# A change to a kernel

A Trainium2 kernel in Tile. Each change is traced through the code before it is run; then its result is given, and at the end why.

## The inputs

From the reference program:

~~~python
D_MODEL = 1024
BATCH = 1
SEQ = 512
DEPTH = 2
HEAD_DIM = 64
ATTN_GROUPS = ((128, 1), (512, 4), (2048, 16))
N_GROUPS = len(ATTN_GROUPS)
HEADS_PER_GROUP = 6
N_ATTN_HEADS = N_GROUPS * HEADS_PER_GROUP
ATTN_WIDTH = N_ATTN_HEADS * HEAD_DIM
ATTN_OUT_WIDTH = HEADS_PER_GROUP * HEAD_DIM
NUM_BUCKETS = 32
MAX_DISTANCE = 2048
RET_HEADS = 4
RET_QK_DIM = 256
RET_V_DIM = 2 * RET_QK_DIM
RET_QK_WIDTH = RET_HEADS * RET_QK_DIM
RET_V_WIDTH = RET_HEADS * RET_V_DIM
RET_CHUNK = 128
ROPE_BASE = 10000.0
D_FF = -(-8 * D_MODEL // (3 * 256)) * 256
ALPHA = (2 * DEPTH) ** 0.25
BETA = (8 * DEPTH) ** -0.25
LN_EPS = 1e-5
GN_EPS = 1e-5
SPLIT_SIZES = (ATTN_WIDTH, ATTN_WIDTH, ATTN_WIDTH,
               RET_QK_WIDTH, RET_QK_WIDTH, RET_V_WIDTH, RET_V_WIDTH,
               D_MODEL, D_MODEL)
IN_COLS = sum(SPLIT_SIZES)
SPLIT_POINTS = tuple(int(v) for v in np.cumsum(SPLIT_SIZES)[:-1])
kernel_name = "hybrid_dilated_attn_retention_deepnorm"
def setup_inputs(seed: int = 0) -> dict:
    key = jax.random.key(seed)
    ks = jax.random.split(key, 14)
    f32 = jnp.float32
    def nrm(k, shape, scale):
        return jax.random.normal(k, shape, f32) * scale
    return {
        "x": nrm(ks[0], (BATCH, SEQ, D_MODEL), 1.0),
        "rel_bias": nrm(ks[1], (NUM_BUCKETS, N_ATTN_HEADS), 0.2),
        "w_in": nrm(ks[2], (DEPTH, D_MODEL, IN_COLS), D_MODEL ** -0.5),
        "b_in": nrm(ks[3], (DEPTH, IN_COLS), 0.02),
        "w_attn_proj": nrm(ks[4], (DEPTH, ATTN_OUT_WIDTH, D_MODEL), BETA * ATTN_OUT_WIDTH ** -0.5),
        "w_ret_proj": nrm(ks[5], (DEPTH, RET_V_WIDTH, D_MODEL), BETA * RET_V_WIDTH ** -0.5),
        "w_out": nrm(ks[6], (DEPTH, D_MODEL, D_MODEL), BETA * D_MODEL ** -0.5),
        "ln1_g": 1.0 + nrm(ks[7], (DEPTH, D_MODEL), 0.02),
        "ln1_b": nrm(ks[8], (DEPTH, D_MODEL), 0.02),
        "w_ffn_gate": nrm(ks[9], (DEPTH, D_MODEL, D_FF), D_MODEL ** -0.5),
        "w_ffn_up": nrm(ks[10], (DEPTH, D_MODEL, D_FF), D_MODEL ** -0.5),
        "w_ffn_down": nrm(ks[11], (DEPTH, D_FF, D_MODEL), BETA * D_FF ** -0.5),
        "ln2_g": 1.0 + nrm(ks[12], (DEPTH, D_MODEL), 0.02),
        "ln2_b": nrm(ks[13], (DEPTH, D_MODEL), 0.02),
    }
def setup_inputs(seed=0):
    import zlib
    import numpy as np
    out = dict(_drawn_inputs(seed))
    spreads = {}
    factors = {'rel_bias': 8.0, 'b_in': 8.0}
    for name, (base, spread) in spreads.items():
        noise = np.random.default_rng([zlib.crc32(name.encode()), seed]).standard_normal(out[name].shape)
        drawn = base * np.exp(spread * noise) if base else spread * noise
        out[name] = __import__('jax').numpy.asarray(drawn.astype(out[name].dtype))
    for name, factor in factors.items():
        out[name] = (out[name] * factor).astype(out[name].dtype)
    return out
~~~

## The kernel

This version passes the check below. Parts that the changes do not touch are left out, as marked.

~~~python
import math
from collections import deque
from contextlib import ExitStack
import numpy as np
import concourse.bass as bass
import concourse.tile as tile
from concourse import mybir
from concourse._compat import with_exitstack
F32 = mybir.dt.float32
F32R = mybir.dt.float32r
AF = mybir.ActivationFunctionType
ALU = mybir.AluOpType
PSUM = bass.MemoryType.PSUM
DRAM = bass.MemoryType.DRAM
P = 128
S = 512
D = 1024
KD = D // P
NI = S // P
DEPTH = 2
HD = 64
HPG = 6
NG = 3
GW = HPG * HD
AW = NG * GW
NB = 32
# ... lines 27 to 29 left out
RV = 512
FF = 2816
COLS = 11648
C_QA, C_KA, C_VA = 0, AW, 2 * AW
# ... lines 34 to 46 left out
def hybrid_kernel(ctx, tc, x, rel_bias, w_in, b_in, w_attn_proj, w_ret_proj, w_out,
# ... lines 48 to 51 left out
    keep = ctx.enter_context(tc.tile_pool(name="keep", bufs=1))
    xop = ctx.enter_context(tc.tile_pool(name="xop", bufs=1))
    rawp = ctx.enter_context(tc.tile_pool(name="rawp", bufs=10))
# ... lines 55 to 61 stand in the diff
    mhalf = keep.tile([P, 1], F32, name="mhalf")
    dve.memset(mhalf, -0.5)
    def mm(ps, a, b, start, stop):
        pe.matmul(ps, lhsT=a, rhs=b, start=start, stop=stop, skip_group_check=True)
# ... lines 66 to 71 left out
    def hilo(src, hi, lo):
        act.copy(out=hi, in_=src)
        dve.tensor_tensor(out=lo, in0=src, in1=hi.bitcast(F32), op=ALU.subtract)
    def raw(name="raw"):
        return rawp.tile([P, 1024], F32, tag="raw", name=name)
    def work(name):
# ... lines 78 to 87 stand in the diff
        t = sm.tile([P, 1], F32, tag="rt", name="rt")
        dve.tensor_scalar(ve, var, EPS, None, op0=ALU.add)
        pool.tensor_tensor(out=y, in0=ve, in1=mhalf, op=ALU.pow)
# ... lines 91 to 94 left out
    side, rate, credit = deque(), [1.0], [0.0]
# ... lines 96 to 101 left out
    def pace(us):
        rate[0], credit[0] = len(side) / us, 0.0
    def drain():
        while side:
# ... lines 106 to 113 stand in the diff
    def operand_tiles():
        return {n: xop.tile([P, 2, 4, 256], F32R, tag=n, name="xo") for n in ANAMES}
    def a_operands(blk, xo, nk=4):
        def put(n, src):
            hilo(src, xo[n][:, 0, :nk], xo[n][:, 1, :nk])
        put("A11", blk["A11"])
        put("A12", blk["A12"])
        s = raw("sch").rearrange("p (k t) -> p k t", k=4)[:, :nk]
        dve.tensor_tensor(out=s, in0=blk["A21"], in1=blk["A22"], op=ALU.subtract)
        put("S1", s)
        dve.tensor_tensor(out=s, in0=s, in1=blk["A11"], op=ALU.subtract)
        put("S2", s)
        dve.tensor_tensor(out=s, in0=s, in1=blk["A12"], op=ALU.add)
        put("S4", s)
        dve.tensor_tensor(out=blk["A21"], in0=blk["A11"], in1=blk["A21"], op=ALU.subtract)
# ... lines 129 to 168 stand in the diff
                ps[c] = psum("ps")
            a = xo[an]
            for q in range(np_):
                for k in range(4):
# ... lines 173 to 184 stand in the diff
            for a in range(2):
                if i in FIRST:
                    ps[c, a] = psum("ps")[:, :n]
                ts_ = slice(a * P, (a + 1) * P)
                for j, ((h, l), k) in enumerate(ks):
                    p_ = ps[c, a]
                    mm(p_, a_[:, 0, j, ts_], h[:, k], i in FIRST and j == 0, False)
# ... lines 192 to 198 stand in the diff
            pass
    def staggered(groups, n=3):
        groups = list(groups)
        for g in groups[:n]:
            next(g)
            next(g)
        for g in groups:
            run(g)
    def block_src(w, k0, nk, c1, c2, n):
        def src(b, u, r):
            half = sum(nk)
            k = k0 + (half if b[1] == "2" else 0) + sum(nk[:u])
            c = c1 if b[2] == "1" else c2
            return [(r, w[:, k:k + nk[u], c:c + n])]
# ... lines 213 to 251 stand in the diff
    y_d = drp.tile([RH * NI * P, S], F32, name="y_d")
    g_d = drp.tile([2, KD * P, S], F32, name="g_d")
    spill = drp.tile([S, D], F32, name="spill")
    def bias_vectors():
        tab = sm.tile([NB + 1, NG * HPG], F32, tag="tab", name="tab", bufs=1)
        dve.memset(tab[NB:NB + 1], NEG)
        pool.dma_start(tab[:NB], rel_bias)
        hots = [work("hot") for _ in range(NG)]
        parts = ((0, 0, L0), (1, L0, L1), (2, L0 + L1, L1))
        for g, o, n in parts:
            pool.dma_start(hots[g][:NB + 1, :n], c_hot[:, o:o + n])
        def one(g, o, n):
            hot = hots[g]
            px = psum()
            mm(px[:HPG, :n], tab[:, g * HPG:(g + 1) * HPG], hot[:NB + 1, :n], True, True)
            bv = work("bv")
            dve.tensor_copy(bv[:HPG, :n], px[:HPG, :n])
            pool.dma_start(bias_d[:, o:o + n], bv[:HPG, :n])
        ops = [lambda a=a: one(*a) for a in parts]
        return ops + [lambda: pool.dma_start(bias_r, bias_d.rearrange("h n -> (h n)").partition_broadcast(P))]
    bflat = bias_r[:]
    def toeplitz(h, off, n):
# ... lines 274 to 280 stand in the diff
        def scores(i, od):
            tk = slice(i * P, (i + 1) * P)
            pxs = [psum() for _ in range(2)]
# ... lines 284 to 292 left out
            s = wk.tile([P, 2, 2 * P], F32, tag="w2", name="s")
# ... lines 294 to 300 left out
        def turn(i, od):
            pxs, s, j0 = wrk[i, od]
            sT = wk.tile([P, 2, 2 * P], F32, tag="w2", name="sT")
            for hh, px in enumerate(pxs):
                for j in range(j0, 2):
                    pe.transpose(px[:, (2 + j) * P:(3 + j) * P], s[:, hh, j * P:(j + 1) * P], ident)
                act.copy(out=sT[:, hh, j0 * P:], in_=px[:, (2 + j0) * P:])
            wrk[i, od] = (pxs, sT, j0)
        def values(i, od):
# ... lines 310 to 316 stand in the diff
        fa = sm.tile([P, 2, NI, 2], F32, tag="fa", name="fa", bufs=2)
        mb = sm.tile([P, NI, 4], F32, tag="mb", name="mb", bufs=2)
        wb = sm.tile([P, NI, 2], F32, tag="wb", name="wb", bufs=2)
# ... lines 320 to 356 left out
        ops = []
        order = ((0, scores), (2, values), (1, turn)) if hp < 2 else ((1, turn), (0, scores), (1, values))
        for t in range(len(blocks) + 2):
            for lag, f in order:
                if 0 <= t - lag < len(blocks):
                    ops.append(lambda f=f, b=blocks[t - lag]: f(*b))
                elif t >= len(blocks):
                    ops.append(nothing)
            if t == 0:
                ops += [nothing] * 2
# ... lines 367 to 386 stand in the diff
        def plus(o_, i_, b):
            act.activation(out=o_, in_=i_, func=AF.Identity, bias=b)
        heads = [{} for _ in range(RH)]
        lay = ExitStack()
        yap = lay.enter_context(tc.tile_pool(name="yap", bufs=1))
        yaT = yap.tile([P, NG, S], F32, name="yaT")
# ... lines 393 to 397 left out
        def slot(name="op", dt=F32R):
            return opp.tile([P, 2, S], dt, tag="op", name=name)
        def rotary(h):
            cq, ck = C_QR + h * RQ, C_KR + h * RQ
            def src(b, u, r):
                k = 4 if b[1] == "2" else 0
                t = P if b[2] == "2" else 0
                v = r.rearrange("p k (q c) -> p k q c", q=2)
                return [(v[:, :, j], w_l[:, k:k + 4, c + t:c + t + P]) for j, c in enumerate((cq, ck))]
# ... lines 407 to 427 left out
            for j in range(2):
# ... lines 429 to 437 left out
                for t in (t1, t3):
                    o_ = slot("rot")
                    hilo(t, o_[:, 0], o_[:, 1])
# ... lines 441 to 470 stand in the diff
            def left(i, t):
                vr[i] = slot("vr")
                hilo(t, vr[i][:, 0], vr[i][:, 1])
            def gate(i, t):
                if i // 2 not in pairs:
# ... lines 476 to 492 stand in the diff
                px = psum()
                for _ in range(WARM):
# ... lines 495 to 519 stand in the diff
                    b = aw.tile([P, 2, 2 * P], F32, tag="bias", name="bias")
                    pool.dma_start(b[:, 0], toeplitz(h, 0, 2 * P))
                    pool.dma_start(b[:, 1, :P], toeplitz(h, L0, P))
                    pool.dma_start(b[:, 1, P:], toeplitz(h, L0 + L1, P))
# ... lines 524 to 535 stand in the diff
            load_bias(0)
            qk = {}
            pairs = [(hp, g) for hp in range(HPG // 2) for g in range(NG)]
            def qk_group(ts):
                n = len(ts)
                cols = [g * GW + hp * P for hp, g in ts]
                def src(b, u, r):
                    k = 4 if b[1] == "2" else 0
                    c0 = C_KA if b[2] == "2" else C_QA
                    v = r.rearrange("p k (q c) -> p k q c", q=n)
                    return [(v[:, :, j], w_l[:, k:k + 4, c0 + c:c0 + c + P]) for j, c in enumerate(cols)]
# ... lines 547 to 583 left out
            done = 0
            for n, (lo, hi) in enumerate(((0, 2), (2, 4), (4, 6), (6, 8), (8, 9))):
                run(qk_group(pairs[lo:hi]))
                while done < HPG // 2 and hi >= 3 * done + 3:
                    hp = done
                    done += 1
# ... lines 590 to 596 stand in the diff
                    pace((22, 32, 36)[hp])
            side.extend([nothing] * 4 + tail[:1] + [nothing] * 4 + tail[1:2] + [nothing] * 3 + tail[2:])
            pace(42)
# ... lines 600 to 603 left out
            drain()
        with tc.tile_pool(name="ret", bufs=1) as rp:
# ... lines 606 to 621 left out
            def ret_outputs(h):
                ys = {}
                def one(i):
                    po = psum()
                    for j in range(i + 1):
                        sl, o = heads[h]["p"][j], (i - j) * P
                        vr = heads[h]["v"][j]
                        mm3(po, sl[:, 0, o:o + P], sl[:, 1, o:o + P], vr[:, 0], vr[:, 1], j == 0, j == i)
                    st = sm.tile([P, 6], F32, tag="st", name="st")
                    mv = sm.tile([P, 2], F32, tag="mv", name="mv")
# ... lines 632 to 638 stand in the diff
                    px = psum()
                    for t in range(NI):
                        pe.transpose(px[:, t * P:(t + 1) * P], ys[i][:, t * P:(t + 1) * P], ident)
                    o_ = work("yt")
                    act.copy(out=o_, in_=px)
                    nc.sync.dma_start(y_d[h * RV:(h + 1) * RV, i * P:(i + 1) * P].rearrange("(t p) s -> p t s", p=P),
# ... lines 645 to 652 stand in the diff
                    c = (C_GB if b[2] == "2" else C_GA) + d * P
                    return [(r, w_l[:, k:k + 4, c:c + 256])]
                right = Right(src, [(4, 256)])
                s_ = [slot("sg", F32) for _ in range(2)]
                sn = {}
                def ev(i, a, ps):
# ... lines 659 to 675 left out
            for h in range(RH):
                if h:
                    pace(18)
# ... lines 679 to 686 stand in the diff
            pace(50)
            for d in range(0, KD, 2):
                run(gate_group(d))
            drain()
# ... lines 691 to 706 stand in the diff
            for n, h, hf in (("A11", 0, 0), ("A12", 1, 0), ("A21", 0, 1), ("A22", 1, 1)):
                t = raw("yr").rearrange("p (k t) -> p k t", k=4)
# ... lines 709 to 725 stand in the diff
                    act.mul(out=v, in_=p2, mul=-1.0)
# ... lines 727 to 735 stand in the diff
            l = wp.tile([P, 1024], F32R, tag="wlo", name="wlo")[:, :NG * 256].rearrange("p (a b) -> p a b", a=NG)
            hilo(rw, h, l)
            for e in range(2):
                cs = slice(e * P, (e + 1) * P)
                ps = psum("ps")
                for t in range(NG):
# ... lines 742 to 785 stand in the diff
                def ev(i, a, ps):
                    t, hf, lead = {1: (a, 0, 1), 2: (a, 0, 0), 5: (2 + a, 1, 1), 6: (a, 1, 1), 3: (a, 1, 0),
                                   7: (2 + a, 1, 0), 4: (2 + a, 0, 1)}[i]
                    o_ = xt[:, t, hf * 512:(hf + 1) * 512]
                    op = ALU.subtract if i in (6, 7) else ALU.add
                    if first and lead:
                        dve.scalar_tensor_tensor(out=o_, in0=o_, scalar=ALPHA, in1=ps, op0=ALU.mult, op1=op)
                    else:
                        dve.tensor_tensor(out=o_, in0=o_, in1=ps, op=op)
                    if last and i in (2, 3, 7, 4):
                        dve.bn_stats(out=stats[t][:, hf], in_=o_)
# ... lines 797 to 812 stand in the diff
                    w = wg_l if b[2] == "2" else wu_l
                    return [(r, w[:, k:k + 4, f * P:f * P + 256])]
                right = Right(src, [(4, 256)])
                sn = {}
                top, bot = ht[:, f:f + 2, :256], ht[:, f:f + 2, 256:]
                def ev(i, a, ps):
# ... lines 819 to 824 left out
                    elif i == 3:
                        dve.tensor_tensor(out=top, in0=p2, in1=sn[6], op=ALU.subtract)
                        act.activation(out=top, in_=top, func=AF.Silu)
                        pool.tensor_tensor(out=top, in0=top, in1=sn[1], op=ALU.mult)
                    elif i == 7:
                        dve.tensor_tensor(out=bot, in0=sn[5], in1=p2, op=ALU.subtract)
# ... lines 831 to 844 stand in the diff
                a, b = slice(f0, f0 + n), slice(f0 + n, f1)
# ... lines 846 to 856 stand in the diff
    return np.where(dist < me, dist, np.minimum(large, NB - 1)).astype(np.int32)
def _constants():
# ... lines 859 to 867 left out
    hot = np.zeros((NB + 1, L0 + 2 * L1), np.float32)
# ... lines 869 to 874 left out
    b1 = np.where(rel1 >= 0, bk, NB)
    b2 = np.where((rel1 >= 0) & (rel1 % 4 == 0), bk, NB)
    hot[b0, i0] = 1.0
# ... lines 878 to 883 left out
def kernel(**inputs):
# ... lines 885 to 895 left out
    for name, a in arrays.items():
        args.append(nc.dram_tensor(name, a.shape, mybir.dt.from_np(a.dtype), kind="ExternalInput").ap())
    args.append(nc.dram_tensor("out", (S, D), F32, kind="ExternalOutput").ap())
# ... lines 899 to 902 left out
~~~

## The check

Each version is built for the chip and then run in the instruction-level simulator with its race detector on. The run must end, and the outputs must be finite and agree with the reference within bounds. A version can fail by a data race, a semaphore race, a deadlock, NaN or inf, wrong values, a read of memory that it has not written, or a refusal by the build. The simulator fills memory that was never written with NaN and refuses most reads of bytes that still belong to an earlier tile. Tile gives a tile its slot at its first write; tiles of one tag take their slots in the order in which the code first writes them, while other ready work may be reordered; a deadlock over slots is found when the kernel is built.

## Change 1, to the kernel above

~~~diff
--- before.py
+++ after.py
@@ -55,7 +55,7 @@
     wp = ctx.enter_context(tc.tile_pool(name="wp", bufs=4))
     wk = ctx.enter_context(tc.tile_pool(name="wk", bufs=6))
     sm = ctx.enter_context(tc.tile_pool(name="sm", bufs=4))
-    bcp = ctx.enter_context(tc.tile_pool(name="bcp", bufs=2))
+    bcp = ctx.enter_context(tc.tile_pool(name="bcp", bufs=1))
     drp = ctx.enter_context(tc.tile_pool(name="drp", bufs=1, space=DRAM))
     psm = ctx.enter_context(tc.tile_pool(name="psm", bufs=8, space=PSUM))
     ident = keep.tile([P, P], F32, name="ident")
@@ -78,10 +78,15 @@
         return wk.tile([P, S], F32, tag="w2", name=name)
     def rows(w):
         return w.rearrange("(k p) c -> p k c", p=P)
-    def bcast(src, n):
-        b = bcp.tile([P, S], F32, tag="bc", name="bc")
-        pool.dma_start(b[:, :n], src.partition_broadcast(P))
-        return b[:, :n]
+    def bcast(srcs):
+        b = bcp.tile([P, 1152], F32, tag="bc", name="bc")
+        o, out_ = 0, []
+        for src in srcs:
+            n = src.shape[0]
+            pool.dma_start(b[:, o:o + n], src.partition_broadcast(P))
+            out_.append(b[:, o:o + n])
+            o += n
+        return out_
     def rstd_of(var):
         ve = sm.tile([P, 1], F32, tag="ve", name="ve")
         y = sm.tile([P, 1], F32, tag="ry", name="ry")
@@ -106,8 +111,8 @@
             side.popleft()()
     def nothing():
         pass
-    ORDER = ((1, "A11", "B11"), (2, "A12", "B21"), (5, "S1", "P1"), (6, "S2", "P2"),
-             (3, "S4", "B22"), (7, "S3", "P3"), (4, "A22", "P4"))
+    ORDER = ((1, "A11", "B11"), (2, "A12", "B21"), (5, "S1", "P1"), (3, "S4", "B22"),
+             (6, "S2", "P2"), (7, "S3", "P3"), (4, "A22", "P4"))
     CHAIN = {1: "A", 6: "A", 7: "A", 4: "A", 2: "X", 5: "C", 3: "C"}
     FIRST = (1, 2, 5)
     ANAMES = ("A11", "A12", "S1", "S2", "S4", "S3", "A22")
@@ -129,40 +134,56 @@
         put("S3", blk["A21"])
         put("A22", blk["A22"])
     class Right:
+        HOME = {"P1": "B11", "P2": "B11", "P4": "B11", "P3": "B12"}
+        ADD = {"P1": "B12", "P2": "B22", "P4": "B21", "P3": "B22"}
         def __init__(self, src, shapes):
-            self.shapes = shapes
-            self.t = {}
-            for n in ("B11", "B21", "P1", "B22", "P3"):
-                for u in range(len(shapes)):
-                    r = self.view(raw(), u)
-                    first = {"P1": "B11", "P3": "B12"}.get(n, n)
-                    for sl, ap in src(first, u, r):
+            self.src, self.shapes, self.t = src, shapes, {}
+        def load(self, *names):
+            for n in names:
+                for u in range(len(self.shapes)):
+                    r = self.t[n, u] = self.view(raw(), u)
+                    for sl, ap in self.src(n, u, r):
                         nc.sync.dma_start(sl, ap)
-                    if n in ("P1", "P3"):
-                        for sl, ap in src({"P1": "B12", "P3": "B22"}[n], u, r):
-                            pool.dma_start(sl, ap, accum_op=ALU.add)
-                    self.t[n, u] = r
         def view(self, t, u):
             a, b = self.shapes[u]
             return t[:, :a * b].rearrange("p (a b) -> p a b", a=a)
-        def get(self, n):
-            out_ = []
+        def add(self, n):
             for u in range(len(self.shapes)):
-                src = self.t["P1" if n in ("P2", "P4") else n, u]
-                if n in ("P2", "P4"):
-                    add_(src, self.t["B22" if n == "P2" else "B21", u])
-                h = wp.tile([P, 1024], F32R, tag="whi", name="whi")
-                l = wp.tile([P, 1024], F32R, tag="wlo", name="wlo")
-                h, l = self.view(h, u), self.view(l, u)
-                hilo(src, h, l)
+                r = self.t[self.HOME[n], u]
+                (pool if n in ("P1", "P3") else dve).tensor_tensor(out=r, in0=r, in1=self.t[self.ADD[n], u], op=ALU.add)
+        def high(self, n):
+            out_, todo = [], []
+            for u in range(len(self.shapes)):
+                src = self.t[self.HOME.get(n, n), u]
+                h = self.view(wp.tile([P, 1024], F32R, tag="whi", name="whi"), u)
+                l = self.view(wp.tile([P, 1024], F32R, tag="wlo", name="wlo"), u)
+                act.copy(out=h, in_=src)
+                todo.append((l, src, h))
                 out_.append((h, l))
-            return out_
-    def add_(dst, src):
-        dve.tensor_tensor(out=dst, in0=dst, in1=src, op=ALU.add)
-    def wide(right, np_, xo, ev):
+            def low():
+                for l, src, h in todo:
+                    dve.tensor_tensor(out=l, in0=src, in1=h.bitcast(F32), op=ALU.subtract)
+            return out_, low
+        def begin(self, n):
+            if n == "B11":
+                self.load("B11", "B21")
+            elif n == "P1":
+                self.load("B12", "B22")
+                self.add("P1")
+                self.add("P3")
+            elif n in ("P2", "P4"):
+                self.add(n)
+            return self.high(n)
+        def operands(self, hold):
+            ahead = None
+            for i, (_, _, bn) in enumerate(ORDER):
+                now, low = ahead or self.begin(bn)
+                low()
+                ahead = self.begin(ORDER[i + 1][2]) if i + 1 < len(ORDER) and i != hold else None
+                yield now
+    def wide(right, np_, xo, ev, hold=None):
         ps = {}
-        for i, an, bn in ORDER:
-            (h, l), = right.get(bn)
+        for (i, an, bn), ((h, l),) in zip(ORDER, right.operands(hold)):
             h, l = (v.rearrange("p k (q c) -> p k q c", q=np_) for v in (h, l))
             c = CHAIN[i]
             if i in FIRST:
@@ -173,12 +194,14 @@
                     mm3(ps[c][:, q * 256:(q + 1) * 256], h[:, k, q], l[:, k, q], a[:, 0, k], a[:, 1, k],
                         i in FIRST and q == 0 and k == 0, k == 3)
                     tick(0.36)
-            ev(i, 0, ps[c][:, :np_ * 256])
+            if i != 3:
+                ev(i, 0, ps[c][:, :np_ * 256])
+            if i == 6:
+                ev(3, 0, ps["C"][:, :np_ * 256])
             yield
-    def tall(right, n, xo, ev):
+    def tall(right, n, xo, ev, hold=None):
         ps = {}
-        for i, an, bn in ORDER:
-            units = right.get(bn)
+        for (i, an, bn), units in zip(ORDER, right.operands(hold)):
             ks = [(u, k) for u in units for k in range(u[0].shape[1])]
             c = CHAIN[i]
             a_ = xo[an]
@@ -192,7 +215,10 @@
                     mm(p_, a_[:, 0, j, ts_], l[:, k], False, False)
                     mm(p_, a_[:, 1, j, ts_], h[:, k], False, j == len(ks) - 1)
                     tick(0.68 * n / 512)
-                ev(i, a, ps[c, a])
+                if i != 3:
+                    ev(i, a, ps[c, a])
+                if i == 6:
+                    ev(3, a, ps["C", a])
             yield
     def run(g):
         for _ in g:
@@ -213,39 +239,42 @@
         return src
     def halves(w, k0, nk, c1, c2, n):
         return Right(block_src(w, k0, nk, c1, c2, n), [(k, n) for k in nk])
-    def to_xo(src, i, xo, cp):
+    def to_xo(src, i, xo, cp, gb=None):
         a = i % 2
         ts_ = slice(a * P, (a + 1) * P)
-        def turned(hf):
+        def turned(hf, v):
             px = psum()
             for d in range(4):
                 pe.transpose(px[:, d * P:(d + 1) * P], src[:, (4 * hf + d) * P:(4 * hf + d + 1) * P], ident)
-            return px.rearrange("p (d t) -> p d t", d=4)
+            px = px.rearrange("p (d t) -> p d t", d=4)
+            if gb is None:
+                act.copy(out=v, in_=px)
+            else:
+                for d in range(4):
+                    act.activation(out=v[:, d], in_=px[:, d], func=AF.Identity, scale=gb[0][:, 4 * hf + d:4 * hf + d + 1],
+                                   bias=gb[1][:, 4 * hf + d:4 * hf + d + 1])
+        def part(name):
+            return work(name).rearrange("p (d t) -> p d t", d=4)
         def put(n, v):
             hilo(v, xo[n][:, 0, :, ts_], xo[n][:, 1, :, ts_])
+        c1, c2 = cp[0][:, :, ts_], cp[1][:, :, ts_]
         if i < 2:
-            for hf, n in ((0, "A11"), (1, "A12")):
-                px = turned(hf)
-                put(n, px)
-                act.copy(out=cp[hf][:, :, ts_], in_=px)
+            for hf, n, v in ((0, "A11", c1), (1, "A12", c2)):
+                turned(hf, v)
+                put(n, v)
         else:
-            c1, c2 = cp[0][:, :, ts_], cp[1][:, :, ts_]
-            v1 = work("xv").rearrange("p (d t) -> p d t", d=4)
-            s = work("xs").rearrange("p (d t) -> p d t", d=4)
-            px = turned(0)
-            act.copy(out=v1, in_=px)
-            px = turned(1)
-            dve.tensor_tensor(out=s, in0=v1, in1=px, op=ALU.subtract)
+            v1, v2, s = part("xv"), part("xw"), part("xs")
+            turned(0, v1)
+            turned(1, v2)
+            dve.tensor_tensor(out=s, in0=v1, in1=v2, op=ALU.subtract)
             put("S1", s)
             dve.tensor_tensor(out=s, in0=s, in1=c1, op=ALU.subtract)
+            pool.tensor_tensor(out=v1, in0=c1, in1=v1, op=ALU.subtract)
             put("S2", s)
-            put("A22", px)
             dve.tensor_tensor(out=s, in0=s, in1=c2, op=ALU.add)
             put("S4", s)
-            dve.tensor_tensor(out=v1, in0=c1, in1=v1, op=ALU.subtract)
             put("S3", v1)
-    def copies():
-        return [raw("xc").rearrange("p (d t) -> p d t", d=4) for _ in range(2)]
+            put("A22", v2)
     bias_d = drp.tile([HPG, L0 + 2 * L1], F32, name="bias_d")
     bias_r = drp.tile([P, HPG * (L0 + 2 * L1)], F32, name="bias_r")
     v_d = drp.tile([S, AW], F32, name="v_d")
@@ -274,7 +303,7 @@
         return bass.AP(tensor=bflat.tensor, offset=bflat.offset + h * (L0 + 2 * L1) + off + P - 1,
                        ap=[[HPG * (L0 + 2 * L1) - 1, P], [1, n]])
     def attention_pair(hp, qk, v, yp, bias, yaT):
-        y = yp.tile([P, 2, NI, P], F32, tag="y", name="y")
+        y = yp.tile([P, 2, NI, P], F32, tag="y", name="y", bufs=2)
         nm = sm.tile([P, 2, NI, 2], F32, tag="nm", name="nm", bufs=2)
         ls = sm.tile([P, 2, NI, 2], F32, tag="ls", name="ls", bufs=2)
         wrk = {}
@@ -310,7 +339,7 @@
             pxs, sT, j0 = wrk.pop((i, od))
             for hh, px in enumerate(pxs):
                 cs = slice(hh * HD, (hh + 1) * HD)
-                vs = (v[:, i - 1, 0, cs] if i else None, v[:, i, 0, cs]) if od == 0 else (v[:, i, 1, cs], v[:, i, 2, cs])
+                vs = (v[i - 1][:, 0, cs] if i else None, v[i][:, 0, cs]) if od == 0 else (v[i][:, 1, cs], v[i][:, 2, cs])
                 for j in range(j0, 2):
                     mm(px[:, :HD], sT[:, hh, j * P:(j + 1) * P], vs[j], j == j0, j == 1)
                 dve.tensor_copy(y[:, od, i, hh * HD:(hh + 1) * HD], px[:, :HD])
@@ -367,20 +396,67 @@
         ops.append(swap)
         tail = [weigh, lambda: (scale(0), scale(1)), lambda: place(0), lambda: place(1)]
         return ops, tail
+    def biased(right, n, b1, b2, left, right_done, xo, hold=None):
+        sn = {}
+        def ev(i, a, ps):
+            if i in (1, 5, 6):
+                s = sn[i, a] = work("sn")[:, :n]
+                dve.tensor_tensor(out=s, in0=ps, in1=b1 if i == 1 else b2,
+                                  op=ALU.subtract if i == 6 else ALU.add)
+            elif i == 2:
+                dve.tensor_tensor(out=sn[1, a], in0=ps, in1=sn[1, a], op=ALU.add)
+                left(a, sn[1, a])
+            elif i == 3:
+                dve.tensor_tensor(out=sn[6, a], in0=ps, in1=sn[6, a], op=ALU.subtract)
+                right_done(a, sn[6, a])
+            elif i == 7:
+                dve.tensor_tensor(out=sn[5, a], in0=sn[5, a], in1=ps, op=ALU.subtract)
+                right_done(2 + a, sn[5, a])
+            elif i == 4:
+                s = work("sn")[:, :n]
+                dve.tensor_tensor(out=s, in0=ps, in1=b1, op=ALU.add)
+                left(2 + a, s)
+        return tall(right, n, xo, ev, hold)
+    VB = 288
+    def values_begin(ly, xo, later):
+        b_l = b_in[ly]
+        bv, = bcast((b_l[C_VA:C_VA + AW],))
+        def group(t):
+            c1, c2 = t * VB, 2 * VB + t * VB
+            def put(c):
+                def f(i, s):
+                    nc.sync.dma_start(v_d[i * P:(i + 1) * P, c:c + VB], s)
+                return f
+            return biased(halves(rows(w_in[ly]), 0, (2, 2), C_VA + c1, C_VA + c2, VB), VB, bv[:, c1:c1 + VB],
+                          bv[:, c2:c2 + VB], put(c1), put(c2), xo, 1 - t)
+        side.extend(later)
+        pace(12)
+        groups = [group(0), group(1)]
+        for g in (groups[0], groups[0], groups[1]):
+            next(g)
+        drain()
+        return groups
     xo = operand_tiles()
-    def layer(ly, xo):
+    def layer(ly, xo, va):
         w_l = rows(w_in[ly])
         b_l = b_in[ly]
-        bT = sm.tile([P, COLS // P], F32, tag="bT", name="bT", bufs=1)
+        nb_ = COLS // P
+        bT = sm.tile([P, nb_ + 4 * KD], F32, tag="bT", name="bT", bufs=2)
         bn = sm.tile([P, COLS // P], F32, tag="bn", name="bn", bufs=1)
         b8 = sm.tile([P, 9], F32, tag="b8", name="b8", bufs=1)
-        braw = sm.tile([COLS // P, P], F32, tag="braw", name="braw", bufs=1)
-        pool.dma_start(braw, b_l.rearrange("(a b) -> a b", b=P))
+        braw = sm.tile([nb_ + 4 * KD, P], F32, tag="braw", name="braw", bufs=1)
+        pool.dma_start(braw[:nb_], b_l.rearrange("(a b) -> a b", b=P))
+        norms = [None] * 4
+        for n_, src in enumerate((ln1_g, ln1_b, ln2_g, ln2_b)):
+            o = nb_ + n_ * KD
+            pool.dma_start(braw[o:o + KD], src[ly].rearrange("(a b) -> a b", b=P))
+            norms[n_] = bT[:, o:o + KD]
         def bias_cols():
             px = psum()
-            pe.transpose(px[:, :COLS // P], braw, ident[:COLS // P, :COLS // P])
-            dve.tensor_copy(bT, px[:, :COLS // P])
-            dve.tensor_scalar(bn, bT, -1.0, None, op0=ALU.mult)
+            n = nb_ + 4 * KD
+            pe.transpose(px[:, :n], braw, ident[:n, :n])
+            dve.tensor_copy(bT, px[:, :n])
+            dve.tensor_scalar(bn, bT[:, :nb_], -1.0, None, op0=ALU.mult)
             dve.tensor_scalar(b8, bT[:, :9], HD ** -0.5, None, op0=ALU.mult)
         def col(t, c):
             return t[:, c // P:c // P + 1]
@@ -441,30 +517,9 @@
                     pair.append(o_)
                 rot.append(pair)
             heads[h]["q"], heads[h]["k"] = rot
-        def biased(right, n, b1, b2, left, right_done):
-            sn = {}
-            def ev(i, a, ps):
-                if i in (1, 5, 6):
-                    s = sn[i, a] = work("sn")[:, :n]
-                    dve.tensor_tensor(out=s, in0=ps, in1=b1 if i == 1 else b2,
-                                      op=ALU.subtract if i == 6 else ALU.add)
-                elif i == 2:
-                    dve.tensor_tensor(out=sn[1, a], in0=ps, in1=sn[1, a], op=ALU.add)
-                    left(a, sn[1, a])
-                elif i == 3:
-                    dve.tensor_tensor(out=sn[6, a], in0=ps, in1=sn[6, a], op=ALU.subtract)
-                    right_done(a, sn[6, a])
-                elif i == 7:
-                    dve.tensor_tensor(out=sn[5, a], in0=sn[5, a], in1=ps, op=ALU.subtract)
-                    right_done(2 + a, sn[5, a])
-                elif i == 4:
-                    s = work("sn")[:, :n]
-                    dve.tensor_tensor(out=s, in0=ps, in1=b1, op=ALU.add)
-                    left(2 + a, s)
-            return tall(right, n, xo, ev)
         def ret_values_gates(h):
             cv, cg = C_VR + h * RV, C_GR + h * RV
-            b1, b2 = bcast(b_l[cv:cv + RV], RV), bcast(b_l[cg:cg + RV], RV)
+            b1, b2 = bcast((b_l[cv:cv + RV], b_l[cg:cg + RV]))
             vr = heads[h]["v"] = [None] * NI
             gs = heads[h]["g"] = [None] * NI
             pairs = {}
@@ -476,17 +531,8 @@
                     pairs[i // 2] = slot("gs", F32)
                 gs[i] = pairs[i // 2][:, i % 2]
                 act.activation(out=gs[i], in_=t, func=AF.Silu)
-            yield from biased(halves(w_l, 0, (2, 2), cv, cg, RV), RV, b1, b2, left, gate)
+            yield from biased(halves(w_l, 0, (2, 2), cv, cg, RV), RV, b1, b2, left, gate, xo)
         with tc.tile_pool(name="attn", bufs=1) as ap_, tc.tile_pool(name="attw", bufs=4) as aw:
-            VB = 288
-            def attn_values(t):
-                c1, c2 = C_VA + t * VB, C_VA + 2 * VB + t * VB
-                b1, b2 = bcast(b_l[c1:c1 + VB], VB), bcast(b_l[c2:c2 + VB], VB)
-                def put(c):
-                    def f(i, s):
-                        nc.sync.dma_start(v_d[i * P:(i + 1) * P, c - C_VA:c - C_VA + VB], s)
-                    return f
-                return biased(halves(w_l, 0, (2, 2), c1, c2, VB), VB, b1, b2, put(c1), put(c2))
             if ly == 0:
                 warm = work("warm")
                 dve.memset(warm, 0.0)
@@ -495,25 +541,21 @@
                     mm(px, warm[:, :P], warm, True, True)
                 nc.sync.dma_start(ident, c_id)
                 xs = [slot("x0", F32) for _ in range(NI)]
-                cp = copies()
+                cp = [slot("xc", F32).rearrange("p a (b t) -> p (a b) t", b=2) for _ in range(2)]
+                for i in range(NI):
+                    for hf in range(2):
+                        (nc.sync if i < 2 else act).dma_start(xs[i][:, hf], x[i * P:(i + 1) * P, hf * S:(hf + 1) * S])
                 for i in range(2):
-                    for hf in range(2):
-                        nc.sync.dma_start(xs[i][:, hf], x[i * P:(i + 1) * P, hf * S:(hf + 1) * S])
-                g0 = attn_values(0)
-                for i in range(2, NI):
-                    nc.sync.dma_start(xs[i], x[i * P:(i + 1) * P].rearrange("p (a b) -> p a b", a=2))
-                for i in range(NI):
                     to_xo(xs[i].rearrange("p a b -> p (a b)"), i, xo, cp)
-            else:
-                g0 = attn_values(0)
+                va = values_begin(0, xo, [lambda i=i: to_xo(xs[i].rearrange("p a b -> p (a b)"), i, xo, cp) for i in (2, 3)])
             pool.dma_start(cos, c_cos)
             pool.dma_start(sin, c_sin)
             side.extend([nothing] * 2 + [bias_cols])
             if ly == 0:
                 side.extend(bias_vectors())
             pace(30)
-            run(g0)
-            run(attn_values(1))
+            for g in va:
+                run(g)
             def load_bias(hp):
                 bs = []
                 for h in (2 * hp, 2 * hp + 1):
@@ -524,12 +566,12 @@
                     bs.append(b)
                 bias[hp] = bs
             def load_v(hp):
-                v = ap_.tile([P, NI, NG, P], F32, tag="v", name="v", bufs=2)
-                c = hp * P
-                nc.sync.dma_start(v[:, :, 0], v_d[:, c:c + P].rearrange("(i p) c -> p i c", p=P))
-                for g in (1, 2):
-                    c = g * GW + hp * P
-                    nc.sync.dma_start(v[:, :, g], v_d[:, c:c + P].rearrange("(l r) c -> l r c", r=4))
+                v = [ap_.tile([P, NG, P], F32, tag="v", name="v", bufs=6) for _ in range(NI)]
+                for i in range(NI):
+                    c = hp * P
+                    nc.sync.dma_start(v[i][:, 0], v_d[i * P:(i + 1) * P, c:c + P])
+                    vr = v_d[:, GW:].rearrange("(l r) (g e) -> r l g e", r=4, g=2)[i]
+                    nc.sync.dma_start(v[i][:, 1:], vr[:, :, c:c + P])
                 return v
             drain()
             bias = {}
@@ -590,7 +632,7 @@
                     ops, t_ = attention_pair(hp, [qk[hp, g] for g in range(NG)], load_v(hp), ap_, bias, yaT)
                     if hp + 1 < HPG // 2:
                         ops.insert(17, lambda hp=hp: load_bias(hp + 1))
-                    for at, f in zip((5, 5, 2, 0), reversed(tail)):
+                    for at, f in zip((27, 25, 22, 15), reversed(tail)):
                         ops.insert(at, f)
                     side.extend(ops)
                     tail = t_
@@ -632,7 +674,7 @@
                     dve.bn_stats(out=st, in_=po)
                     dve.bn_aggr(out=mv, in_=st)
                     rs = rstd_of(mv[:, 1:2])
-                    y = ys[i] = rp.tile([P, RV], F32, tag="yb", name="yb", bufs=2)
+                    y = ys[i] = rp.tile([P, RV], F32, tag="yb", name="yb", bufs=4)
                     dve.tensor_scalar(y, po, mv[:, 0:1], rs, op0=ALU.subtract, op1=ALU.mult)
                     pool.tensor_tensor(out=y, in0=y, in1=heads[h]["g"][i], op=ALU.mult)
                 def turn(i):
@@ -645,8 +687,9 @@
                                       o_.rearrange("p (t s) -> p t s", t=NI))
                 ops = [lambda i=i: one(i) for i in range(NI)]
                 tr = [lambda i=i: turn(i) for i in range(NI)]
-                return [ops[0], nothing, ops[1], tr[0], nothing, ops[2], tr[1], nothing, nothing, ops[3], tr[2],
-                        nothing, nothing, nothing, tr[3]]
+                n = [nothing]
+                return ops[:1] + n * 2 + ops[1:2] + n * 2 + ops[2:3] + tr[:1] + n * 2 + ops[3:] + tr[1:2] + n * 3 \
+                    + tr[2:3] + n * 4 + tr[3:]
             def gate_group(d):
                 def src(b, u, r):
                     k = 4 if b[1] == "2" else 0
@@ -679,8 +722,8 @@
                     run(rotary(h))
                     drain()
                     g = ret_values_gates(h)
-                side.extend(ret_scores(h))
-                pace(14 if h == 0 else 26)
+                side.extend([nothing] * (6 if h else 1) + ret_scores(h))
+                pace(14 if h == 0 else 30)
                 run(g)
                 drain()
                 side.extend(ret_outputs(h))
@@ -691,16 +734,16 @@
         mid.close()
         merged = ExitStack()
         mp = merged.enter_context(tc.tile_pool(name="mp", bufs=1))
+        sa = mp.tile([P, KD, S], F32, name="sa")
         sb = mp.tile([P, KD, S], F32, name="sb")
-        sa = mp.tile([P, KD, S], F32, name="sa")
+        ya = mp.tile([P, 2, NG, S], F32R, name="ya")
         r_ = mp.tile([P, KD, S], F32, name="r")
-        ya = mp.tile([P, 2, NG, S], F32R, name="ya")
         for t, b in ((sa, 0), (sb, 1)):
             for hf in range(2):
                 pool.dma_start(t[:, 4 * hf:4 * hf + 4], g_d[b, hf * 512:(hf + 1) * 512].rearrange("(d p) s -> p d s", p=P))
-        hilo(yaT, ya[:, 0], ya[:, 1])
         wa_l, wr_l = rows(w_attn_proj[ly]), rows(w_ret_proj[ly])
         yo = operand_tiles()
+        mo = {}
         y_v = y_d.rearrange("(h t p) s -> p h t s", h=RH, p=P)
         def y_blocks(rr):
             blk = {}
@@ -709,17 +752,31 @@
                 nc.sync.dma_start(t, y_v[:, 2 * rr + h, :, hf * 256:(hf + 1) * 256])
                 blk[n] = t
             return blk
+        def m_part(n):
+            d, t = {"A11": (0, 0), "A12": (4, 0), "A21": (0, 256), "A22": (4, 256)}[n]
+            return sa[:, d:d + 4, t:t + 256]
+        def m_put(n):
+            if not mo:
+                mo.update(operand_tiles())
+            hilo(m_part(n), mo[n][:, 0], mo[n][:, 1])
         def ret_group(rr, e, yo):
             k0 = 8 * rr
             right = halves(wr_l, k0, (4,), e * 256, 512 + e * 256, 256)
             lo, hi = slice(2 * e, 2 * e + 2), slice(4 + 2 * e, 6 + 2 * e)
-            sn = {}
+            done = {2: (lo, 0, "A11"), 3: (hi, 0, "A12"), 7: (hi, 1, ""), 4: (lo, 1, "")}
             def ev(i, a, ps):
                 p2 = ps.rearrange("p (q t) -> p q t", q=2)
                 o = {1: (lo, 0), 2: (lo, 0), 4: (lo, 1), 3: (hi, 0), 6: (hi, 0), 5: (hi, 1), 7: (hi, 1)}[i]
-                v = r_[:, o[0], o[1] * 256:(o[1] + 1) * 256]
+                t_ = slice(o[1] * 256, (o[1] + 1) * 256)
+                v = r_[:, o[0], t_]
                 if rr == 1:
                     dve.tensor_tensor(out=v, in0=v, in1=p2, op=ALU.subtract if i in (6, 7) else ALU.add)
+                    if i in done:
+                        d = done[i][0]
+                        dve.tensor_tensor(out=v, in0=v, in1=sb[:, d, t_], op=ALU.mult)
+                        dve.tensor_tensor(out=sa[:, d, t_], in0=sa[:, d, t_], in1=v, op=ALU.add)
+                        if e == 1 and done[i][2]:
+                            m_put(done[i][2])
                 elif i in (1, 5, 4):
                     act.copy(out=v, in_=p2)
                 elif i == 6:
@@ -727,9 +784,7 @@
                 else:
                     dve.tensor_tensor(out=v, in0=v, in1=p2, op=ALU.subtract if i == 7 else ALU.add)
             return wide(right, 2, yo, ev)
-        blk = y_blocks(0)
-        a_operands(blk, yo)
-        for dp in range(KD // 2):
+        def attn_proj(dp):
             rw = raw("wa")[:, :NG * 256].rearrange("p (a b) -> p a b", a=NG)
             nc.sync.dma_start(rw, wa_l[:, :, dp * 256:(dp + 1) * 256])
             h = wp.tile([P, 1024], F32R, tag="whi", name="whi")[:, :NG * 256].rearrange("p (a b) -> p a b", a=NG)
@@ -742,44 +797,57 @@
                     mm3(ps, h[:, t, cs], l[:, t, cs], ya[:, 0, t], ya[:, 1, t], t == 0, t == NG - 1)
                 v = sa[:, 2 * dp + e]
                 dve.tensor_tensor(out=v, in0=v, in1=ps, op=ALU.mult)
-        for rr in range(2):
-            if rr:
-                yo = operand_tiles()
-                a_operands(blk, yo)
-            for e in range(2):
-                run(ret_group(rr, e, yo))
-                if rr == 0 and e == 0:
-                    blk = y_blocks(1)
-                if rr == 1:
-                    for d0 in (2 * e, 4 + 2 * e):
-                        for d in (d0, d0 + 1):
-                            pool.tensor_tensor(out=sb[:, d], in0=sb[:, d], in1=r_[:, d], op=ALU.mult)
-                            dve.tensor_tensor(out=sa[:, d], in0=sa[:, d], in1=sb[:, d], op=ALU.add)
-        mo = operand_tiles()
-        a_operands({"A11": sa[:, :4, :256], "A12": sa[:, 4:, :256], "A21": sa[:, :4, 256:], "A22": sa[:, 4:, 256:]}, mo)
+        blk = y_blocks(0)
+        a_operands(blk, yo)
+        run(ret_group(0, 0, yo))
+        for t in range(NG):
+            hilo(yaT[:, t], ya[:, 0, t], ya[:, 1, t])
+        blk = y_blocks(1)
+        run(ret_group(0, 1, yo))
+        for dp in range(KD // 2):
+            attn_proj(dp)
+        yo = operand_tiles()
+        a_operands(blk, yo)
+        for e in range(2):
+            run(ret_group(1, e, yo))
+        s_ = raw("sch").rearrange("p (k t) -> p k t", k=4)
+        dve.tensor_tensor(out=s_, in0=m_part("A21"), in1=m_part("A22"), op=ALU.subtract)
+        def s_put(n, v):
+            hilo(v, mo[n][:, 0], mo[n][:, 1])
+        s_put("S1", s_)
+        dve.tensor_tensor(out=s_, in0=s_, in1=m_part("A11"), op=ALU.subtract)
+        s_put("S2", s_)
+        dve.tensor_tensor(out=s_, in0=s_, in1=m_part("A12"), op=ALU.add)
+        s_put("S4", s_)
+        v = m_part("A21")
+        pool.tensor_tensor(out=v, in0=m_part("A11"), in1=v, op=ALU.subtract)
+        s_put("S3", v)
+        m_put("A22")
         merged.close()
         lay.close()
         with tc.tile_pool(name="fin", bufs=1) as fp:
+            ht = fp.tile([P, FF // P, S], F32, name="ht")
+            fp.tile([P, S], F32, name="gap")
+            g_, b_ = (fp.tile([P, D], F32, name=n) for n in ("lng", "lnb"))
             xt = fp.tile([P, NI, D], F32, name="xtok")
             res = x if ly == 0 else spill
             pool.dma_start(xt, res.rearrange("(i p) d -> p i d", p=P))
             stats = [fp.tile([P, 2, 6], F32, tag=f"stats{i}", name="stats") for i in range(NI)]
             def ln_par(gsrc, bsrc):
-                g_ = fp.tile([P, D], F32, tag="lng", name="lng")
-                b_ = fp.tile([P, D], F32, tag="lnb", name="lnb")
                 pool.dma_start(g_, gsrc.partition_broadcast(P))
                 pool.dma_start(b_, bsrc.partition_broadcast(P))
-                return g_, b_
-            def norm(i, g_, b_, dst=None):
-                xi = xt[:, i]
+            def norm(i):
                 mv = sm.tile([P, 2], F32, tag="mv", name="mv")
+                nb = sm.tile([P, 1], F32, tag="nb", name="nb")
                 dve.bn_aggr(out=mv, in_=stats[i])
                 rs = rstd_of(mv[:, 1:2])
-                dve.scalar_tensor_tensor(out=xi, in0=xi, scalar=mv[:, 0:1], in1=g_, op0=ALU.subtract, op1=ALU.mult)
-                n = D if dst is None else D // 2
+                dve.scalar_tensor_tensor(out=nb, in0=mv[:, 0:1], scalar=-1.0, in1=rs, op0=ALU.mult, op1=ALU.mult)
+                act.activation(out=xt[:, i], in_=xt[:, i], func=AF.Identity, scale=rs, bias=nb)
+            def whole(i, eng, dst=None, n=D):
                 for c in range(0, D, n):
-                    o_ = xi[:, c:c + n]
-                    dve.scalar_tensor_tensor(out=o_, in0=o_, scalar=rs, in1=b_[:, c:c + n], op0=ALU.mult, op1=ALU.add)
+                    o_ = xt[:, i, c:c + n]
+                    eng.tensor_tensor(out=o_, in0=o_, in1=g_[:, c:c + n], op=ALU.mult)
+                    eng.tensor_tensor(out=o_, in0=o_, in1=b_[:, c:c + n], op=ALU.add)
                     if dst is not None:
                         nc.sync.dma_start(dst[:, c:c + n], o_)
             def residual(first, last, done):
@@ -797,16 +865,16 @@
                     if last and i in (3, 4):
                         done(t)
                 return ev
-            g_, b_ = ln_par(ln1_g[ly], ln1_b[ly])
+            ln_par(ln1_g[ly], ln1_b[ly])
             xo1 = operand_tiles()
-            cp1 = copies()
+            cp1, cp2 = ([ht[:, f:f + 2].rearrange("p f (b t) -> p (f b) t", b=2) for f in fs] for fs in ((18, 20), (0, 2)))
             def mixed(i):
-                norm(i, g_, b_)
-                to_xo(xt[:, i], i, xo1, cp1)
+                norm(i)
+                side.extend([nothing] * (6 if i % 2 == 0 else 1))
+                side.append(lambda: to_xo(xt[:, i], i, xo1, cp1, norms[:2]))
+                pace(10)
             run(tall(halves(rows(w_out[ly]), 0, (2, 2), 0, 512, 512), 512, mo, residual(True, True, mixed)))
-            g2, b2 = ln_par(ln2_g[ly], ln2_b[ly])
             wg_l, wu_l, wd_l = rows(w_ffn_gate[ly]), rows(w_ffn_up[ly]), rows(w_ffn_down[ly])
-            ht = fp.tile([P, FF // P, S], F32, name="ht")
             def ffn_group(f):
                 def src(b, u, r):
                     k = 4 if b[1] == "2" else 0
@@ -831,14 +899,29 @@
                         act.activation(out=bot, in_=bot, func=AF.Silu)
                     else:
                         dve.tensor_tensor(out=bot, in0=bot, in1=p2, op=ALU.mult)
-                return wide(right, 2, xo1, ev)
-            staggered((ffn_group(f) for f in range(0, FF // P, 2)), 3)
+                return wide(right, 2, xo1, ev, 1 if f < 6 else None)
+            groups = [ffn_group(f) for f in range(0, FF // P, 2)]
+            for g in groups[:3]:
+                next(g)
+                next(g)
+            drain()
+            for i in range(NI):
+                whole(i, pool)
+            for n, g in enumerate(groups):
+                run(g)
+            ln_par(ln2_g[ly], ln2_b[ly])
             final = ly == DEPTH - 1
+            later = []
             def ended(i):
-                norm(i, g2, b2, out[i * P:(i + 1) * P] if final else None)
-                if not final:
-                    pool.dma_start(spill[i * P:(i + 1) * P], xt[:, i])
-                    to_xo(xt[:, i], i, xo2, cp2)
+                norm(i)
+                if final:
+                    whole(i, dve, out[i * P:(i + 1) * P], D // 2)
+                elif i < 2:
+                    side.extend([nothing] * (1 if i else 6))
+                    side.append(lambda: to_xo(xt[:, i], i, xo2, cp2, norms[2:]))
+                    pace(10)
+                else:
+                    later.append(lambda: to_xo(xt[:, i], i, xo2, cp2, norms[2:]))
             for part, (f0, f1) in enumerate(FPARTS):
                 n = (f1 - f0) // 2
                 ho = operand_tiles()
@@ -846,11 +929,18 @@
                 a_operands({"A11": ht[:, a, :256], "A12": ht[:, b, :256], "A21": ht[:, a, 256:], "A22": ht[:, b, 256:]}, ho, n)
                 last = part == len(FPARTS) - 1
                 if last and not final:
-                    xo2, cp2 = operand_tiles(), copies()
+                    xo2 = operand_tiles()
                 run(tall(halves(wd_l, f0, (2, n - 2), 0, 512, 512), 512, ho, residual(part == 0, last, ended)))
-            return None if final else xo2
+            if final:
+                return None, None
+            va2 = values_begin(ly + 1, xo2, [nothing] * 7 + later[:1] + [nothing] + later[1:])
+            for i in range(NI):
+                whole(i, pool)
+                pool.dma_start(spill[i * P:(i + 1) * P], xt[:, i])
+            return xo2, va2
+    va = None
     for ly in range(DEPTH):
-        xo = layer(ly, xo)
+        xo, va = layer(ly, xo, va)
 def _bucket(dist):
     me = NB // 2
     large = me + (np.log(np.maximum(dist, me) / me) / np.log(MAXD / me) * (NB - me)).astype(np.int32)
~~~

### Trace

1. Hunks in order.
   - `bcp`: `bufs` goes from 2 to 1, and the `bc` tile becomes `[P, 1152]`, filled by several broadcasts.
   - `ORDER`: product 3 moves ahead of product 6.
   - `Right`: five tile names become four (B11, B21, B12, B22). Loads become lazy, sums run on engines, and `high`/`low` are split with one operand set of look-ahead and a `hold`. Tags: `raw` (10 slots), `whi` and `wlo` (4 each).
   - `wide` and `tall`: `ev(3)` is delayed until after product 6.
   - `to_xo`: takes an optional scale and bias `gb` and copies first; new work tiles.
   - `attention_pair`: `y` gets two buffers and `v` becomes a list of four tiles.
   - `biased` moves out of the layer, and `values_begin` is new: it opens two value groups in an interleaved way.
   - `layer`: `bT` holds 91 + 32 columns, `braw` has 123 rows, and `va` is passed in.
   - Retention, merge, norm and FFN: reordering of side work, `mo` written early, `ht` allocated first and lent as `cp1`/`cp2`, scale and shift moved into `whole`.

2. Are the new operand sums right in value? `begin("P1")` loads B12 and B22, then `add("P1")` gives B11 += B12 and `add("P3")` gives B12 += B22. P2 adds B22 to B11, and P4 adds B21. The removed code formed P1 = B11+B12, P3 = B12+B22, P2 = P1+B22, P4 = P2+B21. These match, and P1 reads B12 before P3 overwrites it, since `self.add("P1")` stands first.

3. Does the deferred `low` read a source that has already been changed? Trips of `operands` without a hold:
   - First: `begin("B11")`, `low()`, then `begin("B21")`.
   - Second: B21's `low()`, then `begin("P1")`, which changes B11. B11's `low` was emitted in the first trip.
   - Third: P1's `low()`, then `begin("B22")`.
   - Fourth: B22's `low()`, then `begin("P2")`, which adds to B11 after P1's low part was taken.
   - Last: P4's `low()`, with no look-ahead.
   Each `low()` precedes the next in-place add on its home tile, so the values hold.

4. Does the delayed `ev(3)` still find its data? Chain C receives products 5 and 3, and chain A receives 1, 6, 7, 4. After product 6 `ev(6)` creates `sn[6]`, and `ev(3, 0, ps["C"]...)` follows. In `tall` the same order holds per `a`. Bank C is held for one product longer; `tall` then holds A and C, four banks, beside a second group's two A banks. This fits in eight.

5. Operand slots: `whi` has 4. A `tall` group takes 2 units per operand and 2 ahead, which is 4. With `hold` the second group starts with no set outstanding from the first. Operands are consumed by matmuls emitted before the sets that replace them, so these tags advance.

6. Now the `raw` tag, under `values_begin`. The pool line is `rawp = ctx.enter_context(tc.tile_pool(name="rawp", bufs=10))`, unchanged, and every `raw()` uses `tag="raw"`. The groups are `halves(rows(w_in[ly]), 0, (2, 2), ...)`, so `shapes` is [(2, 288), (2, 288)]: two units. `load` calls `raw()` per name and per unit. A group therefore needs 4 × 2 = 8 tiles in all.

   Order of first writes from `for g in (groups[0], groups[0], groups[1]): next(g)`:
   - `next(g0)`: `begin("B11")` runs `self.load("B11", "B21")`, giving tiles 1–2 (B11) and 3–4 (B21). The look-ahead `begin("B21")` loads nothing.
   - `next(g0)` again: index 1 equals `hold` (1 − 0 = 1), so there is no look-ahead.
   - `next(g1)`: `begin("B11")` gives tiles 5–6 (B11) and 7–8 (B21). Index 0 equals `hold` (0), so there is no look-ahead.
   Eight slots are taken.

   Then `for g in va: run(g)` resumes g0. Its third trip runs `begin("P1")`, hence `self.load("B12", "B22")`: B12 is tiles 9–10, and B22 is tiles 11–12. Only ten slots exist.

7. Can any of tiles 1–10 be released before tile 11 is written?
   - Tiles 1–2 (g0 B11) are the home of P1, P2 and P4. P2 adds B22, which is tiles 11–12.
   - Tiles 3–4 (g0 B21) are read by `add("P4")`, whose destination B11 first receives B22 in P2.
   - Tiles 9–10 (g0 B12) receive B22 in `add("P3")`, which needs tiles 11–12.
   - Tiles 5–8 (g1 B11 and B21) are last used in g1's P2 and P4 adds. Those need g1's own B12 and B22, whose raw tiles come after 11 and 12 in the code.
   Every holder waits, directly or through tag order, on a slot for tile 11. A release depends on all accessors of the tile, and reordering cannot help because tiles of one tag are first written in code order.

8. Could the count be smaller in layer 0? No other `raw` tile is live there: `xs` and `cp` come from `slot`, which is the `op` tag. Earlier raw users would only make it worse. Could `hold` have postponed the loads of g1? It suppresses only the look-ahead; `now, low = ahead or self.begin(bn)` still runs `load("B11", "B21")` for g1's first trip. The count of 12 against 10 stands.

9. The FFN groups, for comparison: `wide` has one unit, so three started groups hold 6 raw tiles. g0 then adds 2, making 8, and ends before the next one adds. No excess there.

10. Remaining places, briefly.
   - `mo` reuses the `xo` tags while `yo` is in use: A11 is rewritten at `done[2]`, after product 1 of the last group was issued, and A12 at `done[3]`, after product 2. Both precede no later reader of `yo`'s tiles of those names.
   - `braw` is filled on rows 0–90 by `braw[:nb_]` and rows 91–122 by four loads of 8, so all 123 rows that the transpose reads are written.
   - `gap` is never written and never read.
   - `whole(i, pool)` works on SBUF tiles only, so GpSimd never meets PSUM.
   - `cp1` lies in `ht` 18–21 and is read by the last `to_xo`, drained before the groups that write those rows.
   None of these changes the finding.

11. Weighing. The slot cycle in step 7 is certain on every schedule, lies in the first value projection of layer 0, and would be met while the build allocates slots. No certain earlier fault appeared in the printed lines; the SBUF total cannot be formed from them. The forecast is a deadlock over the `raw` slots, found at build.

Verdict before the run: it deadlocks (chance of passing: 4 in 100).

### Result

The version deadlocked.

~~~text
DeadlockException: Deadlock detected!
Tile bc_2813 (needed by I-2814, InstDMACopy from kernel.py::86) is waiting for a slot of tag 'bc' (without tag= or offset=, a tile's tag is its name) of pool 'bcp' (bufs=1); all of that tag's slots are held by bc_177.
Tile raw_382 (needed by I-383, InstDMACopy from kernel.py::146) is waiting for a slot of tag 'raw' (without tag= or offset=, a tile's tag is its name) of pool 'rawp' (bufs=10); all of that tag's slots are held by raw_179, raw_181, raw_183, raw_185, raw_292, raw_294, raw_296, raw_298, raw_378, raw_380.
Tile sn_432 (needed by I-433, InstTensorTensor from kernel.py::404) is waiting for a slot of tag 'w2' of pool 'wk' (bufs=6); all of that tag's slots are held by hot_372, hot_373, hot_374, sn_321, sn_336, sn_417.
If the tiles on a line above must be live at the same time, raise bufs= for their tag or give some of them another tag.
  line 989, in kernel: with tile.TileContext(nc) as tc:
~~~

## Trying a fix

Steps 6 and 7 found the `raw` cycle: `raw_382` is the eleventh tile. The `w2` line shows a second excess: `hot_372` to `hot_374`, the second group's `sn_321` and `sn_336`, and the first group's `sn_417` fill six slots, so `sn_432` waits. Two groups alone peak at 2 + 4 = 6 in the first group's product 6. The three hots, written early in `bias_vectors`, no longer fit once `values_begin` opens both groups. The `bc` line likely only follows. B21 is needed in product 2, so loading it there leaves the held second group with two raw tiles: 8 + 2 = 10. Making each hot inside `one` frees three `w2` slots. Both cures keep the interleaving and add no SBUF, unlike larger `bufs`.

~~~diff
--- before.py
+++ after.py
@@ -166,6 +166,6 @@
             return out_, low
         def begin(self, n):
-            if n == "B11":
-                self.load("B11", "B21")
+            if n in ("B11", "B21"):
+                self.load(n)
             elif n == "P1":
                 self.load("B12", "B22")
@@ -286,10 +286,8 @@
         dve.memset(tab[NB:NB + 1], NEG)
         pool.dma_start(tab[:NB], rel_bias)
-        hots = [work("hot") for _ in range(NG)]
         parts = ((0, 0, L0), (1, L0, L1), (2, L0 + L1, L1))
-        for g, o, n in parts:
-            pool.dma_start(hots[g][:NB + 1, :n], c_hot[:, o:o + n])
         def one(g, o, n):
-            hot = hots[g]
+            hot = work("hot")
+            pool.dma_start(hot[:NB + 1, :n], c_hot[:, o:o + n])
             px = psum()
             mm(px[:HPG, :n], tab[:, g * HPG:(g + 1) * HPG], hot[:NB + 1, :n], True, True)
~~~

The first value group now takes all eight of its raw tiles while the second holds two, exactly ten; the second loads B21 after the first has finished. The `w2` tag peaks at six, and a hot depends only on its load and one matmul. No pool grows. The fit has no spare slot, and the build stopped before the retention, merge and FFN parts were proved, so a later deadlock or a misplaced side step remains possible. Chance of passing: 72 in 100.

The patched version read memory that it had not written, or went out of bounds.

~~~text
RuntimeError: Attempt to read data for sbuf tensor xo_11170 (id: 1449) accessed memory that's potentially conflicting with
  - xo_11144 (line 120, id: 1441)
~~~

### A second try, on top of the first

The deadlocks are gone; a fault they hid now shows. `xo_11144` and `xo_11170` lie 26 numbers and 8 ids apart. Seven tiles, `sch` and the 18 instructions of `a_operands` separate `ho = operand_tiles()` from `xo2 = operand_tiles()`, so both are likely A11, in the last FFN part of layer 0. There `ended(0)` and `ended(1)` only queue `to_xo`, behind six fillers and one. A last part with `n` of 3 (likely, as 22 blocks halve to 11) leaves about 8.16 µs after the second `pace(10)`, at 8 items per 10 µs: six pops, and `to_xo(1)` stays queued. `values_begin` then emits product 1, which reads the unwritten half of A11. A `drain()` before `side.extend(later)` supplies the order whatever `n` is, and keeps the interleaving of items 2 and 3.

~~~diff
--- before.py
+++ after.py
@@ -428,4 +428,5 @@
             return biased(halves(rows(w_in[ly]), 0, (2, 2), C_VA + c1, C_VA + c2, VB), VB, bv[:, c1:c1 + VB],
                           bv[:, c2:c2 + VB], put(c1), put(c2), xo, 1 - t)
+        drain()
         side.extend(later)
         pace(12)
~~~

Both first transposes are now emitted before any value matmul of layer 1, so A11 and A12 are whole when read; items 2 and 3 still drain before product 5. In layer 0 the queue is likely empty there, so nothing changes. No tile is added and the `to_xo` calls for tiles 0 and 1 need no `w2` slot. The w_out to FFN handover has the same shape, but with four blocks its count just suffices. Layer 1 remains unproved, in values as well. Chance of passing: 77 in 100.

The patched version passed the check.

The last run passed the simulator's check and was not made on a chip. It bears out the `drain()` but not the count behind it, since `tick` and `FPARTS` are left out; nor were the `raw` and `w2` cures run apart. The patch cures the faults, giving up the early loads of B21 and the hots, and some spreading of side work. The w_out to FFN handover still relies on pacing; a `drain()` would secure it.

## Why change 1 failed

The deciding rule, from the check and the message: a tag's tiles are first written in code order into `bufs` slots, so when all of them are held, the release of at least one must not depend on the tile that waits or on a later tile of that tag. Before the change one value group loaded 5 × 2 = 10 raw tiles, and the next came after `run(g0)`.

Whether the `w2` line is a cycle of its own is not shown. Product 3 must wait until `ev(5)` has read chain C, and the readers of the hots come at a pace set in the left-out `tick`, but other ready work may be reordered, and no run cured `raw` alone. The `bc` line is likely a consequence.

The second fault has another rule: a read depends on writes that the code has already emitted, and a write still queued in `side` is none. Before the change `ended` called `to_xo` directly, so all four calls stood before the next layer's matmuls. In the changed version the pace alone decided whether the first two did.

On a chip. The build stops while the instructions are being ordered, so no program exists and nothing reaches a chip.

The trace in hindsight. The forecast was right. Steps 6 and 7 decided it and hold.

Step 4's "held for one product longer" is true only against the end of product 3: in both versions chain C opens with the third product and is read out after the fifth, so the change does not lengthen its hold.

The first gap is `w2`. Step 1 noted new work tiles, but no step added the `hot` tiles to the `sn` tiles of two open groups, so the message's third line was not foreseen.

The second gap is the queued transposes. Step 10 followed the drain of the last `to_xo` for `cp1`, but no step asked whether the calls for tiles 0 and 1 leave the queue before the next layer's product 1. The deadlock hid this, and the run after the first patch showed it. The patched version removes both shortages and drains before that product.

To carry over. When a change opens a second generator before the first has finished, count for every shared tag the tiles of both groups plus any side-work tiles still unread, from the point where the first group resumes to its end, since the excess may come only at a later load or product. Compare each sum with that tag's `bufs`, even after one shortage has been found. When a change moves a write into a paced queue, find a `drain()` before the first read, or count the pops at the smallest size.
